# A change to a kernel

A Trainium2 kernel in raw Bass. Each change is traced through the code before it is run; then its result is given, and at the end why.

## The inputs

From the reference program:

~~~python
D_MODEL = 1024
BATCH = 1
SEQ = 256
DEPTH = 2
N_MIXERS = 2
ROPE_THETA = 500000.0
ROT_DIM = 16
Q_BLOCK = 128
NORM_EPS = 1e-6
NEG_INF = -1e30
DA_HEAD_DIM = 64
DA_V_DIM = 2 * DA_HEAD_DIM
DA_HEADS = D_MODEL // DA_V_DIM
NSA_HEAD_DIM = 64
NSA_HEADS = D_MODEL // NSA_HEAD_DIM
NSA_KV_GROUPS = 2
NSA_HEADS_PER_GROUP = NSA_HEADS // NSA_KV_GROUPS
NSA_CMP_BLOCK = 32
NSA_CMP_STRIDE = 16
NSA_CMP_HIDDEN = 4 * NSA_HEAD_DIM
NSA_SEL_BLOCK = 64
NSA_TOP_N = 16
NSA_WINDOW = 512
NSA_FORCE = 1e4
NSA_IN_DIM = NSA_HEADS * NSA_HEAD_DIM + 6 * NSA_KV_GROUPS * NSA_HEAD_DIM + 3 * NSA_HEADS
MOE_GROUPS = 4
MOE_EXPERTS_PER_GROUP = 8
MOE_EXPERTS = MOE_GROUPS * MOE_EXPERTS_PER_GROUP
MOE_TOP_K = 2
MOE_HIDDEN = D_MODEL // 4
GRID_W = 64
ROPE_THETA_2 = 10000.0
EPS = 1e-6
PLE_DIM = 256
MLA_HEADS = 8
MLA_Q_LORA = 256
MLA_KV_LORA = 128
MLA_NOPE = 64
MLA_ROPE = 32
MLA_V = 64
GLA_HEADS = 4
GLA_DK = 64
GLA_DV = 128
GLA_GATE_RANK = 16
GLA_GATE_NORM = 16.0
GLA_CHUNK = 64
def setup_inputs(seed=0):
    out = dict(first_inputs(seed))
    for name, value in second_inputs(seed + 1).items():
        if name != "x":
            out[name + "_2"] = value
    return out
def setup_inputs(seed=0):
    import zlib
    import numpy as np
    out = dict(_drawn_inputs(seed))
    spreads = {}
    factors = {'diff_lambda': 6.576,
     'diff_subln_g': 3.99,
     'nsa_cmp_pos': 8.0,
     'nsa_cmp_b1': 8.0,
     'moe_b_group': 8.0,
     'moe_b_expert': 6.658,
     'mla_q_norm_2': 8.0,
     'mla_kv_norm_2': 8.0,
     'gla_gate_w_fwd_2': 4.258,
     'gla_gate_b_fwd_2': 8.0,
     'gla_gate_w_bwd_2': 4.289,
     'gla_gate_b_bwd_2': 8.0,
     'gla_norm_2': 8.0,
     'gqa_q_norm_2': 8.0,
     'gqa_k_norm_2': 8.0,
     'ple_gate_b_2': 8.0}
    for name, (base, spread) in spreads.items():
        noise = np.random.default_rng([zlib.crc32(name.encode()), seed]).standard_normal(out[name].shape)
        drawn = base * np.exp(spread * noise) if base else spread * noise
        out[name] = __import__('jax').numpy.asarray(drawn.astype(out[name].dtype))
    for name, factor in factors.items():
        out[name] = (out[name] * factor).astype(out[name].dtype)
    return out
~~~

## The kernel

This version passes the check below. Parts that the changes do not touch are left out, as marked.

~~~python
import math
from contextlib import ExitStack
import numpy as np
import concourse.bass as bass
from concourse import mybir
F32 = mybir.dt.float32
BF16 = mybir.dt.bfloat16
I32 = mybir.dt.int32
U32 = mybir.dt.uint32
ALU = mybir.AluOpType
ACT = mybir.ActivationFunctionType
AX = mybir.AxisListType.X
P = 128
T = 256
TT = T // P
D = 1024
C = D // P
EPS = 1e-6
NEG = 1e30
# ... lines 20 to 22 left out
ALPHA = (2.0 * 2) ** 0.25
LAMBDA_INIT = 0.8 - 0.6 * math.exp(-0.3 * 0)
NSA_Q = 1024
NCMP = T // 16 - 1
E1, TOPK, E1_FF = 32, 2, 256
# ... lines 28 to 31 left out
E2, E2_FF = 16, 1024
E2_GROUPS = E2 // 4
assert E1_BLOCKS % 4 == 0 and RING == 12
# ... lines 35 to 41 stand in the diff
                    ("fold", 2 * NCMP), ("cmp_ok", TT * NCMP), ("cmp_bd", 2), ("inv_freq", 1)):
# ... lines 43 to 50 left out
def shape_constants():
    c = np.zeros((P, N_CONST), np.float32)
    def put(name, a):
        at, n = CONST[name]
        c[:a.shape[0], at:at + n] = a
# ... lines 56 to 61 left out
        return r
# ... lines 63 to 68 stand in the diff
    put("rot_mla", rotation(64, 64, 16, P))
    put("before", (i[:, None] < i[None, :]).astype(np.float32))
# ... lines 71 to 96 left out
    put("cos_g", np.tile(cos, (4, 1)))
    put("sin_g", np.tile(sin, (4, 1)))
# ... lines 99 to 105 left out
def program(nc, A, out):
    ctx = ExitStack()
    with ctx:
        sems = {}
        def S(name):
            if name not in sems:
                sems[name] = ctx.enter_context(nc.semaphore(name))
            return sems[name]
        def sb(name, shape, dt=F32):
            return ctx.enter_context(nc.sbuf_tensor(name, shape, dt))
        ps = ctx.enter_context(nc.psum_tensor("ps", [P, 8, 512], F32))
        ring = sb("ring", [P, RING, SLOT])
        cst = sb("cst", [P, N_CONST])
        xT = sb("xT", [P, C, T])
        hT = sb("hT", [P, C, T])
# ... lines 121 to 124 left out
        yT = sb("yT", [P, C, T])
        sqb = sb("sqb", [P, 1024])
# ... lines 127 to 132 left out
        rows1 = sb("rows1", [1, 1100])
        wrb = sb("wr", [P, 2 * C * 52])
# ... lines 135 to 138 left out
        st = sb("st", [P, T])
# ... lines 140 to 146 left out
        Lw = sb("Lw", [P, 4, TT])
        affL = sb("affL", [P, 2, TT, E2 + 4])
# ... lines 149 to 153 left out
        i8 = sb("i8", [P, 2, TT, 8], U32)
        misc = sb("misc", [P, 64])
        eps_col = misc[:, 63:64]
        def K(name, parts=P):
            at, n = CONST[name]
            return cst[0:parts, at:at + n]
        ident = K("ident")
        iota = K("iota")
        h_tok = oT[:, :, :].rearrange("p c t -> p (c t)").rearrange("p (a d) -> p a d", a=TT)
        h_tokk = oT[:, :, :].rearrange("p c t -> p (c t)").rearrange("p (a k q) -> p a k q", a=TT, k=C)
# ... lines 164 to 171 left out
        sq = kT[:, :, :].rearrange("p c t -> p (c t)")
        rowsA = qT[:, 0:2, :].rearrange("p c t -> p (c t)")[:, 0:3 * P].rearrange("p (a n) -> p a n", a=3)
        posi = yT[:, 2, :].bitcast(I32)
        wr = [wrb[:, C * 36 * m:C * 36 * m + C * 36].rearrange("p (k n) -> p k n", k=C) for m in range(2)]
# ... lines 176 to 179 left out
        def psf(b, n=1, rows=slice(0, P)):
            return ps[rows, b:b + n, :].rearrange("p b n -> p (b n)")
# ... lines 182 to 190 left out
        LAM0, GB0, RB0 = 0, 256, 768
# ... lines 192 to 203 left out
        def job(W, k, cols, mm, evac, new=True, last=True, need=None, eng="act"):
# ... lines 205 to 214 left out
        def mm_V(src, k, cols, c0=0, n=None):
# ... lines 216 to 228 left out
        def pair_dst(buf, s):
            return buf[:, 2 * s:2 * s + 2, :].rearrange("p c t -> p (c t)")
# ... lines 231 to 353 left out
        for tt in range(TT):
# ... lines 355 to 405 left out
        span = {a: range(ph[a], ph[b]) for a, b in zip(phases, phases[1:])}
# ... lines 407 to 412 left out
        def finished(j):
# ... lines 414 to 419 stand in the diff
        cd, sd = cosd[:, 0, :], cosd[:, 1, :]
# ... lines 421 to 473 left out
        def step(kind, pairs, rows, first=True, last=True, out=None, scale=64 ** -0.5, coef=None, cmp=None):
# ... lines 475 to 531 left out
        def rtv(first, n, parts=P, **kw):
            v = rt[0:parts, first:first + n]
            return v.rearrange("p (a n) -> p a n", **kw) if kw else v
        rt_lg = rtv(0, 72, a=TT)
        rt_g8, rt_m8, rt_oh4 = rtv(72, 16, a=TT), rtv(88, 16, a=TT), rtv(104, 8, a=TT)
        rt_le, rt_L = rtv(112, 64, a=TT), rtv(304, 64, a=TT)
        rt_oh = rt[:, 176:304].rearrange("p (b a n) -> p b a n", b=2, a=TT)
        rt_c, rt_e, rt_t8 = rtv(432, 20), rtv(452, 8), rtv(460, 8, 32)
        rt_nblk, rt_nblkB, rt_base, rt_cmp = rtv(468, 1, 32), rtv(470, P, 32), rtv(600, 35), rtv(640, E1_SPILL, 32)
        rt_rank, rt_over, rt_at = rtv(820, 64, a=TT), rtv(884, 32), rtv(980, 64, a=TT)
        rt_selT, rt_m8e = rtv(700, T, E2), rtv(960, 8, E2)
        rt_new, rt_count = rtv(740, E1_SPILL, 1), rtv(800, E1_SPILL, 1)
        def rt_sel(n):
            return rtv(368, TT * n, a=TT)
# ... lines 546 to 668 left out
        def _(pe):
# ... lines 670 to 672 left out
            def tr(dst, src, k=P):
                return nc.tensor.transpose(dst, src, ident[0:k, 0:k])
            def project(js):
                for j in js:
                    jb = jobs[j]
                    chunked = jb["need"] and jb["need"][0] == "h_ready"
                    if isinstance(jb["need"], tuple) and not chunked:
                        pe.wait_ge(S(jb["need"][0]), jb["need"][1])
                    if jb["new"]:
                        slot_in(jb["slot"])
                    if j >= 2:
                        await_need(pe, ("job", j - 2))
                    for x, grp in enumerate(jb["mm"](slot_view(jb["slot"], jb["k"], jb["cols"]), j % 2)):
                        for i, (o, l, r, *flags) in enumerate(grp):
                            if chunked and x == 0:
                                pe.wait_ge(S("h_ready"), C * (jb["need"][1] - 1) + i + 1)
                            start, stop = flags or (i == 0, i == len(grp) - 1)
                            last = mmul(o, l, r, start=start, stop=stop)
                    last.then_inc(S(finished(j)[0]), 1)
                    after(j)
# ... lines 693 to 735 left out
            def partition_norms(b):
# ... lines 737 to 753 stand in the diff
# ... lines 754 to 773 left out
            def attention(name):
# ... lines 775 to 810 left out
                def values(x):
# ... lines 812 to 816 left out
                    if x["causal"]:
# ... lines 818 to 820 left out
                        for u, r in enumerate(x["rows"]):
                            last = mmul(ps[r, b, P:T], x["pairs"][u][2][1], pt[:, u, T:T + P], start=False, stop=done,
                                        skip_group_check=True)
# ... lines 824 to 856 left out
                values(xs[-1])
# ... lines 858 to 864 stand in the diff
                mmul(ps[:, 5, 0:n], K("before"), sel[:, 0, :], start=True, stop=True)
# ... lines 866 to 915 stand in the diff
                        last = mmul(ps[:, 4 + k // 4, P * (k % 4):P * (k % 4) + P], h_tokk[:, tt, k, :],
                                    Dg[:, tt, :], start=(tt == 0), stop=(tt == 1))
                return last
            def experts1(m):
# ... lines 920 to 968 left out
                pe.wait_ge(S("tok_ready"), m + 1)
# ... lines 970 to 984 stand in the diff
# ... lines 985 to 990 left out
            def experts2(m, part):
                first, groups, ff = E2_PARTS[part][0], len(E2_PARTS[part]), E2_FF
# ... lines 993 to 998 left out
                if part == 0:
                    pe.wait_ge(S("tok_ready"), m + 1)
                    pe.wait_ge(S("D_ready"), x0 + 1)
                    gather(range(C)).then_inc(S("xg_mm"), 1)
                before = gate_jobs(m - 2, part - 1) if part else span[f"value{m - 2}"]
# ... lines 1004 to 1056 left out
            def gla_stage():
# ... lines 1058 to 1098 left out
                for h in range(4):
                    r, c = slice(64 * (h % 2), 64 * (h % 2) + 64), h // 2
                    for tt in range(TT):
                        o0 = T * (h // 2) + P * tt
                        for d in range(2):
                            mmul(ps[:, 6 + h % 2, o0:o0 + P], gv[:, tt, P * h:P * h + P],
                                 at[d][:, 4 * (h % 2) + 2 * (h // 2) + tt, :], start=(d == 0), stop=False,
                                 skip_group_check=True)
# ... lines 1107 to 1125 left out
            pe.wait_ge(S("lam_ready"), 1)
# ... lines 1127 to 1133 stand in the diff
            for b in range(2 * ADA_FIRST):
                last = tr(ps[:, 3, P * b:P * b + P], ada_rows01[:, P * b:P * b + P])
# ... lines 1136 to 1149 left out
            ada_columns(range(0, 6), (2, 3, 0))
# ... lines 1151 to 1158 stand in the diff
            norm(2)
# ... lines 1160 to 1176 left out
            for tt in range(TT):
                for c in range(C):
                    o0 = 2 * NCMP * (C * tt + c)
                    last = mmul(ps[:, 4, o0:o0 + 2 * NCMP], qT[:, c, P * tt:P * tt + P],
                                kcmp[:, c // 4, :, :].rearrange("p e n -> p (e n)"), start=True, stop=True)
            last.then_inc(S("sc_mm"), 1)
# ... lines 1183 to 1190 stand in the diff
            rope_limit[0] = r_even
# ... lines 1192 to 1196 left out
            attention("mla")
# ... lines 1198 to 1205 stand in the diff
                if part < len(GATE_PARTS):
# ... lines 1207 to 1215 left out
                    ropes_until(r_odd + s)
# ... lines 1217 to 1224 stand in the diff
                if part < len(GATE_PARTS):
# ... lines 1226 to 1228 left out
            pe.wait_ge(S("h_ready"), 9 * C)
            to_tokens(xT, 4)
        @block.scalar
        def _(act):
            func = nc.scalar.activation
            chain = [0]
            def link(ins):
                chain[0] += 1
                ins.then_inc(S("act_chain"), 1)
                act.wait_ge(S("act_chain"), chain[0])
            def ada_row(x):
                act.wait_ge(S("slot_used"), ada_slot(ADA_FIRST + x, 3) + 1)
                func(ada_rows[x], ps[:, o_user["ada", x] % 2, 0:T], ACT.Copy).then_inc(S("ada_evac"), 1)
            def evacuate(js):
                for j in js:
# ... lines 1244 to 1258 stand in the diff
                dst = hT if n < 4 else xT
                for c in range(C):
# ... lines 1261 to 1268 left out
                    else:
                        l, which = (n - 5) // 2, "ln1" if n % 2 else "ln2"
# ... lines 1271 to 1278 stand in the diff
                    srcs, need = pns[i][0], pns[i][4]
                    await_need(act, need)
# ... lines 1281 to 1293 left out
            def attention(name):
# ... lines 1295 to 1332 left out
                        after(i - 2)
# ... lines 1334 to 1357 stand in the diff
            def experts1(m):
                n0, ff, x0 = slot_moe[m], E1_FF, E1_HALVES * m
                def gathered(at, bank):
                    act.wait_ge(S("e1_xg_mm"), x0 + at + 1)
                    half = at % 2
                    func(xpair[at // 2 % 2][:, 4 * half:4 * half + 4, :].rearrange("p k s -> p (k s)"), psf(bank, 2),
# ... lines 1364 to 1374 stand in the diff
                    for h in range(2):
                        func(Yg[:, 512 * h:512 * h + 512], ps[:, 6 + h, :], ACT.Copy).then_inc(S(f"e1_Y{h}"), 1)
            def experts2(m, part):
                first, groups, ff = E2_PARTS[part][0], len(E2_PARTS[part]), E2_FF
                g0, x0, n0, per = moe_g0[m] + first, gather_g0[m] + first, slot_part[m, part], 12 * (ff // 256)
                xf = xg[:, :, :].rearrange("p k s -> p (k s)")
                if part == 0:
                    act.wait_ge(S("xg_mm"), x0 + 1)
                    func(xf, psf(4, 2), ACT.Copy).then_inc(S("xg_ready"), 1)
                with act.Fori(0, groups) as i:
                    act.wait_ge(S("C_mm"), i + (g0 + 1))
                    func(Cg[:, :], ps[:, 6, 0:T], ACT.Copy).then_inc(S("C_ready"), 1)
                    act.wait_ge(S("slot_used"), per * i + (n0 + 2 * per // 3))
                    func(sg[:, :], psf(0, 2), ACT.Silu).then_inc(S("sg_ready"), 1)
                    act.wait_ge(S("xg_mm"), i + (x0 + 2))
                    func(xf, psf(4, 2), ACT.Copy).then_inc(S("xg_ready"), 1)
# ... lines 1391 to 1428 left out
            param(rows1[0:1, LAM0:LAM0 + 256], A["diff_lambda"].rearrange("l a d -> l (a d)"))
# ... lines 1430 to 1436 stand in the diff
            act.wait_ge(S("cpad_zero"), 1)
            func(cpad[:, :, 0], colsA[:, 1, 0:8], ACT.Silu).then_inc(S("cpad_ready"), 1)
            act.wait_ge(S("lam_sum"), 1)
            func(misc[0:1, 4:6], misc[0:1, 2:4], ACT.Exp).then_inc(S("lam_exp"), 1)
# ... lines 1441 to 1445 left out
            func(ada_rows01, ps[:, 0, :], ACT.Copy).then_inc(S("ada_evac"), 1)
# ... lines 1447 to 1449 left out
            func(pTall[:, :, :, :].rearrange("p l k t -> p (l k t)"), psf(5, 2), ACT.Copy).then_inc(S("pT_ready"), 1)
            evacuate(span["diff"][4:])
# ... lines 1452 to 1458 stand in the diff
            evacuate(range(ph["nsa"], nsa_w2))
# ... lines 1460 to 1463 left out
            for m in range(2):
                for g in range(2):
                    src = ps[:, 6, 64 + 32 * m + NCMP * g:64 + 32 * m + NCMP * g + NCMP]
# ... lines 1467 to 1472 left out
            func(vt[:, 0:512], ps[:, 7, :], ACT.Copy).then_inc(S("vt_ready"), 1)
            act.wait_ge(S("sc_sub"), 1)
            for tt in range(TT):
                last = func(PC[:, tt, :, 0:NCMP], PC[:, tt, :, 0:NCMP], ACT.Exp, scale=0.125)
# ... lines 1477 to 1483 stand in the diff
            evacuate(range(ph["even"], ev_uq))
            partition_norms(1)
            evacuate(range(ev_uq, ph["even_out"]))
# ... lines 1487 to 1496 stand in the diff
                    evacuate(gate_jobs(0, part))
            norm(6)
# ... lines 1499 to 1508 stand in the diff
                    evacuate(gate_jobs(1, part))
# ... lines 1510 to 1516 stand in the diff
            chain = [0]
            def link(ins):
                chain[0] += 1
# ... lines 1520 to 1537 stand in the diff
                dve.wait_ge(S("h_ready"), C * (n + 1))
            rope_at = [0]
            def ropes_until(end):
                while rope_at[0] < end:
# ... lines 1542 to 1552 left out
                    V.tensor_tensor(b3, b3, t3, ALU.add).then_inc(S("rope_done"), 1)
# ... lines 1554 to 1622 left out
            def residual(name, gate=None):
                for j in span[name]:
# ... lines 1625 to 1631 left out
                    else:
                        last = V.scalar_tensor_tensor(pair_dst(xT, s), pair_dst(xT, s), ALPHA, ps[:, j % 2, :],
# ... lines 1634 to 1690 stand in the diff
                over = rt_over.rearrange("p (o n) -> p o n", o=1).to_broadcast([P, TT, E1])
                link(V.scalar_tensor_tensor(rt_rank, rt_rank, float(BLK), over, ALU.is_ge, ALU.mult))
                link(V.tensor_tensor(rt_at, rt_at, rt_rank, ALU.add))
# ... lines 1694 to 1701 stand in the diff
# ... lines 1702 to 1710 left out
# ... lines 1711 to 1716 stand in the diff
                lg = ps[:, 4, 0:128].rearrange("p (a n) -> p a n", a=TT)[:, :, 0:E2]
                link(V.tensor_reduce(rt_c[:, 4:6], lg, AX, ALU.max))
                V.tensor_scalar(rt_c[:, 0:2], rt_c[:, 4:6], -1.0, None, ALU.mult).then_inc(S("amax_ready"), 1)
                dve.wait_ge(S("asum_ready"), m - 1)
                link(V.reciprocal(rt_c[:, 4:6], rt_c[:, 2:4]))
                for tt in range(TT):
# ... lines 1723 to 1736 stand in the diff
                link(V.scalar_tensor_tensor(affL[:, 1, :, 0:E2], rk, 1.0, sel, ALU.add, ALU.mult))
# ... lines 1738 to 1744 left out
            def combine1(g):
                at = K("slot_col")[:, g:g + 1]
                link(V.scalar_tensor_tensor(rtmp[:, :], rows_of[:, 0, :], at, rows_of[:, 1, :], ALU.is_equal, ALU.mult))
                V.tensor_tensor(Cgb[:, g % 2, :], rtmp[:, 0:T], rtmp[:, T:2 * T], ALU.add).then_inc(S("e1_C"), 1)
            def experts1(m):
# ... lines 1750 to 1752 left out
                dve.wait_ge(S("lr_ready"), m + 1)
# ... lines 1754 to 1766 left out
                dve.wait_ge(S("e1_y_mm"), m + 1)
# ... lines 1768 to 1775 stand in the diff
                    io = iota[:, 0:32].rearrange("p (o s) -> p o s", o=1).to_broadcast([P, 4, 32])
# ... lines 1777 to 1781 left out
            def experts2(m, part):
                first, groups, ff = E2_PARTS[part][0], len(E2_PARTS[part]), E2_FF
# ... lines 1784 to 1787 left out
                with dve.Fori(0, groups) as i:
# ... lines 1789 to 1799 left out
                    V.tensor_tensor(hid, sg[:, :], psf(2, 2), ALU.mult).then_inc(S("hid_ready"), 1)
                    dve.wait_ge(S("hT_mm"), i + (g0 + 1))
                    V.tensor_copy(hidT[:, 0:ff // P, :].rearrange("p c s -> p (c s)"),
                                  psf(4, 2)[:, 0:ff]).then_inc(S("hidT_ready"), 1)
                    dve.wait_ge(S("y_mm"), i + (g0 + 1))
                    dve.wait_ge(S("y_added"), i + (g0 + m - 1))
                    V.tensor_tensor(yT[:, :, :].rearrange("p c t -> p (c t)"), yT[:, :, :].rearrange("p c t -> p (c t)"),
                                    psf(0, 4), ALU.add).then_inc(S("y_added"), 1)
# ... lines 1808 to 1810 left out
            def embedding(m, part):
                for a in GATE_PARTS[part]:
                    dve.wait_ge(S("proj_evac"), acts_before[ph[f"gate{m - 2}"] + a] + 1)
                    link(V.tensor_tensor(pair_dst(kT, a), pair_dst(kT, a), pair_dst(hT, a), ALU.mult))
# ... lines 1815 to 1823 stand in the diff
                    V.scalar_tensor_tensor(la[d].rearrange("p a n -> p (a n)"), psf(4 + d), 0.0, lnb[d],
                                           ALU.min, ALU.subtract).then_inc(S("la_ready"), 1)
# ... lines 1826 to 2054 left out
~~~

## The check

Each version is built for the chip and then run in the instruction-level simulator with its race detector on. The run must end, and the outputs must be finite and agree with the reference within bounds. A version can fail by a data race, a semaphore race, a deadlock, NaN or inf, wrong values, a read of memory that it has not written, or a refusal by the build. The simulator fills memory that was never written with NaN and refuses most reads of bytes that still belong to an earlier tile.

## Change 1, to the kernel above

~~~diff
--- before.py
+++ after.py
@@ -35,7 +35,7 @@
 CONST = {}
 def _layout():
     at = 0
-    for name, n in (("ident", P), ("ones", P), ("ones64", P), ("rot16", P), ("rot64", P), ("rot_mla", P),
+    for name, n in (("ident", P), ("ones", P), ("mean", P), ("ones64", P), ("rot16", P), ("rot64", P), ("rot_mla", P),
                     ("before", P), ("tri_f", P), ("tri_b", P), ("iota", P), ("slots", 2 * P), ("tri_neg", P),
                     ("slot_col", E1_GROUPS), ("spill", E1), ("first", E1), ("pair", E1_GROUPS // 2),
                     ("cos_m", T), ("sin_m", T), ("cos_g", T), ("sin_g", T),
@@ -63,6 +63,7 @@
     i = np.arange(P)
     put("ident", np.eye(P, dtype=np.float32))
     put("ones", np.ones((P, P), np.float32))
+    put("mean", np.full((P, P), 1.0 / D, np.float32))
     put("ones64", (i[:, None] // 64 == i[None, :] // 64).astype(np.float32))
     put("rot16", rotation(64, 0, ROT_DIM // 2, P))
     put("rot64", rotation(64, 0, 32, P))
@@ -414,6 +415,14 @@
             return ("slot_used", jobs[j]["slot"] + 1) if jobs[j]["last"] else ("job_part", part_no[j] + 1)
         def evacuated(j):
             return ("proj_evac", acts_before[j] + 1) if jobs[j]["eng"] == "act" else ("res_evac", res_no[j] + 1)
+        def x_pair(n, a):
+            if n == 0:
+                return "x_turned", a + 1
+            if n % 2 == 0:
+                return "x_summed", 4 * (n // 2 - 1) + a + 1
+            return evacuated(span[{1: "diff_out", 3: "nsa_out", 5: "even_out", 7: "odd_out"}[n]][a])
+        def tok_bank(tt):
+            return 2 + 4 * tt
         def await_need(eng, need):
             name, value = evacuated(need[1]) if need[0] == "job" else need
             eng.wait_ge(S(name), value)
@@ -737,17 +746,34 @@
                 pn_sums(b)
                 for i in pn_batch[b]:
                     pn_spread(i)
-            def norm(n):
+            def square_sum(n, a):
+                pe.wait_ge(S("sq_ready"), 4 * n + a + 1)
+                for c in (2 * a, 2 * a + 1):
+                    last = mmul(ps[:, 2, 0:T], K("ones"), sq[:, T * c:T * c + T], start=(c == 0), stop=(c == C - 1))
+                if a == 3:
+                    last.then_inc(S("sq_mm"), 1)
+            def mean_sum(n, a):
+                pe.wait_ge(S(x_pair(n, a)[0]), x_pair(n, a)[1])
+                for c in (2 * a, 2 * a + 1):
+                    last = mmul(ps[:, 3, 0:T], K("mean"), xT[:, c, :], start=(c == 0), stop=(c == C - 1))
+                if a == 3:
+                    last.then_inc(S("mean_mm"), 1)
+            def norm(n, out=None, fill=()):
+                first = square_sum if n < 5 else mean_sum
+                for a in range(4):
+                    if out:
+                        project([span[out][a]])
+                        if a:
+                            first(n, a - 1)
+                    else:
+                        first(n, a)
+                if out:
+                    first(n, 3)
                 if n >= 5:
-                    pe.wait_ge(S("x_ready"), n + 1)
-                    for c in range(C):
-                        last = mmul(ps[:, 3, 0:T], K("ones"), xT[:, c, :], start=(c == 0), stop=(c == C - 1))
-                    last.then_inc(S("mean_mm"), 1)
-                for c in range(C):
-                    if c % 2 == 0:
-                        pe.wait_ge(S("sq_ready"), 4 * n + c // 2 + 1)
-                    last = mmul(ps[:, 2, 0:T], K("ones"), sq[:, T * c:T * c + T], start=(c == 0), stop=(c == C - 1))
-                last.then_inc(S("sq_mm"), 1)
+                    project(fill[0:1])
+                    for a in range(4):
+                        square_sum(n, a)
+                project(fill[1:2])
             def ada_part(p, dst):
                 for k in range(C):
                     n = ada_slot(p, k // 2)
@@ -858,7 +884,7 @@
             def to_tokens(src, count):
                 for tt in range(TT):
                     for c in range(C):
-                        last = tr(ps[:, 2 * tt + c // 4, P * (c % 4):P * (c % 4) + P], src[:, c, P * tt:P * tt + P])
+                        last = tr(ps[:, tok_bank(tt) + c // 4, P * (c % 4):P * (c % 4) + P], src[:, c, P * tt:P * tt + P])
                 last.then_inc(S("tok_mm"), 1)
             def rank_of(sel, n, m):
                 pe.wait_ge(S("sel_ready"), m + 1)
@@ -866,50 +892,50 @@
                 mmul(ps[:, 5, 64:64 + n], K("ones"), sel[:, 0, :], start=True, stop=False)
                 return mmul(ps[:, 5, 64:64 + n], K("before"), sel[:, 1, :], start=False, stop=True)
             def router(m, src, n):
-                for tt in range(TT):
-                    for k in range(C):
-                        if tt == 0:
-                            pe.wait_ge(S("h_ready"), C * (2 * m + 1) + k + 1)
-                        last = mmul(ps[:, 4, 64 * tt:64 * tt + n], src[:, k, P * tt:P * tt + P], wr[m][:, k, 0:n],
-                                    start=(k == 0), stop=(k == C - 1 and m >= 2))
-                    if m < 2:
-                        last = mmul(ps[:, 4, 64 * tt:64 * tt + n], K("ones", 1), rows1[0:1, RB0 + 36 * m:RB0 + 36 * m + n],
-                                    start=False, stop=True)
+                def logits(tt):
+                    return ps[:, 4, 64 * tt:64 * tt + n]
+                if m < 2:
+                    for tt in range(TT):
+                        mmul(logits(tt), K("ones", 1), rows1[0:1, RB0 + 36 * m:RB0 + 36 * m + n], start=(tt == 0),
+                             stop=False, skip_group_check=True)
+                for k in range(C):
+                    pe.wait_ge(S("h_ready"), C * (2 * m + 1) + k + 1)
+                    for tt in range(TT):
+                        last = mmul(logits(tt), src[:, k, P * tt:P * tt + P], wr[m][:, k, 0:n],
+                                    start=(m >= 2 and k == 0 and tt == 0), stop=(k == C - 1), skip_group_check=True)
                 last.then_inc(S("logits"), 1)
             def route1(m):
                 router(m, hT, 36)
                 to_tokens(hT, m)
                 sel = rt_sel(E1)
-                rank_of(sel, E1, m)
-                mmul(ps[0:32, 5, 128:129], sel[:, 0, :], K("ones")[:, 0:1], start=True, stop=False)
-                mmul(ps[0:32, 5, 128:129], sel[:, 1, :], K("ones")[:, 0:1], start=False, stop=True)\
-                    .then_inc(S("rank_mm"), 1)
+                pe.wait_ge(S("sel_ready"), m + 1)
+                mmul(ps[0:32, 0, 0:1], sel[:, 0, :], K("ones")[:, 0:1], start=True, stop=False)
+                mmul(ps[0:32, 0, 0:1], sel[:, 1, :], K("ones")[:, 0:1], start=False, stop=True)\
+                    .then_inc(S("number_mm"), 1)
+                rank_of(sel, E1, m).then_inc(S("rank_mm"), 1)
                 pe.wait_ge(S("nblk_ready"), m + 1)
-                mmul(ps[:, 6, 0:32], rt_nblkB, K("before")[0:32, 0:32], start=True, stop=True)
-                mmul(ps[:, 6, 32:33], rt_nblkB, K("ones")[0:32, 0:1], start=True, stop=True)
-                mmul(ps[0:32, 6, 34:35], K("before")[0:32, 0:32], rt_nblk, start=True, stop=True)\
+                mmul(ps[:, 1, 0:32], rt_nblkB, K("before")[0:32, 0:32], start=True, stop=True)
+                mmul(ps[:, 1, 32:33], rt_nblkB, K("ones")[0:32, 0:1], start=True, stop=True)
+                mmul(ps[0:32, 1, 34:35], K("before")[0:32, 0:32], rt_nblk, start=True, stop=True)\
                     .then_inc(S("base_mm"), 1)
                 pe.wait_ge(S("cmp_ready"), m + 1)
                 mmul(ps[0:1, 4, 256:256 + E1_SPILL], K("ones")[0:32, 0:1], rt_cmp, start=True, stop=True)\
                     .then_inc(S("count_mm"), 1)
             def route2(m):
                 values = list(span[f"value{m - 2}"])
-                await_need(pe, ("job", values[0] - 1))
                 router(m, xT, 16)
                 to_tokens(xT, m)
-                pe.wait_ge(S("tok_ready"), m + 1)
-                project(values[:1])
                 pe.wait_ge(S("aff_ready"), m - 1)
                 for tt in range(TT):
-                    last = tr(ps[0:E2, 6, P * tt:P * tt + P], affL[:, 0, tt, 0:E2])
+                    last = tr(ps[0:E2, 5, 256 + P * tt:256 + P * tt + P], affL[:, 0, tt, 0:E2])
                 last.then_inc(S("affT_mm"), 1)
-                project(values[1:3])
+                project(values[2:3])
                 pe.wait_ge(S("selT_ready"), m - 1)
                 for tt in range(TT):
-                    last = tr(ps[:, 6, 256 + 16 * tt:272 + 16 * tt], rt_selT[:, P * tt:P * tt + P], k=E2)
+                    last = tr(ps[:, 5, 128 + 16 * tt:144 + 16 * tt], rt_selT[:, P * tt:P * tt + P], k=E2)
                 last.then_inc(S("sel_mm"), 1)
+                rank_of(rt_sel(E2), E2, m).then_inc(S("rank_mm"), 1)
                 project(values[3:])
-                rank_of(rt_sel(E2), E2, m).then_inc(S("rank_mm"), 1)
             def gather(chunks):
                 for k in chunks:
                     for tt in range(TT):
@@ -970,15 +996,16 @@
                 pe.wait_ge(S("e1_D"), E1_GROUPS // 2 * m + 1)
                 gather_half(0, 0)
                 gather_half(1, 6)
-                pe.wait_ge(S("Lw_ready"), m + 1)
-                for a in range(4):
-                    for tt in range(TT):
-                        o0 = T * (a % 2) + P * tt
-                        last = mmul(ps[:, 2 + a // 2, o0:o0 + P], Lw[:, a, tt:tt + 1].to_broadcast([P, P]), ident,
-                                    start=True, stop=True)
-                last.then_inc(S("lr_mm"), 1)
                 for g in range(E1_GROUPS):
                     gate_up(g)
+                    if g == 0:
+                        pe.wait_ge(S("Lw_ready"), m + 1)
+                        for a in range(4):
+                            for tt in range(TT):
+                                o0 = T * (a % 2) + P * tt
+                                last = mmul(ps[:, 2 + a // 2, o0:o0 + P], Lw[:, a, tt:tt + 1].to_broadcast([P, P]), ident,
+                                            start=True, stop=True)
+                        last.then_inc(S("lr_mm"), 1)
                     if g:
                         scatter(g - 1)
                     hidden_T(g)
@@ -1127,7 +1154,7 @@
             mmul(ps[:, 7, 0:1], K("ones", 1), misc[0:1, 8:9], start=True, stop=True).then_inc(S("lam_mm"), 1)
             norm(0)
             pe.wait_ge(S("cpad_ready"), 1)
-            pe.wait_ge(S("x_ready"), 1)
+            pe.wait_ge(S("x_turned"), 4)
             for p in range(ADA_FIRST):
                 ada_part(p, ps[:, 0, T * p:T * p + T])
             pe.wait_ge(S("ada_evac"), 1)
@@ -1151,8 +1178,7 @@
             partition_norms(0)
             pe.wait_ge(S("pn_done"), 4)
             pe.wait_ge(S("mod_ready"), 2)
-            project(span["diff_out"])
-            norm(1)
+            norm(1, "diff_out")
             pe.wait_ge(S("late_params"), 16 * N_LATE)
             route1(0)
             experts1(0)
@@ -1183,8 +1209,7 @@
             attention("nsa")
             pe.wait_ge(S("o_evac"), o_after["nsa"])
             ada_columns(range(6, 10), (2, 3))
-            project(span["nsa_out"])
-            norm(3)
+            norm(3, "nsa_out")
             route1(1)
             experts1(1)
             norm(4)
@@ -1198,8 +1223,7 @@
             gla_stage()
             partition_norms(2)
             pe.wait_ge(S("pn_done"), 8)
-            project(span["even_out"])
-            norm(5)
+            norm(5, "even_out", span["value0"])
             route2(2)
             for part in range(len(E2_PARTS)):
                 experts2(2, part)
@@ -1217,8 +1241,7 @@
             ropes_until(r_end)
             attention("gqa")
             pe.wait_ge(S("o_evac"), o_after["gqa"])
-            project(span["odd_out"])
-            norm(7)
+            norm(7, "odd_out", span["value1"])
             route2(3)
             for part in range(len(E2_PARTS)):
                 experts2(3, part)
@@ -1244,15 +1267,15 @@
                     if jobs[j]["eng"] == "act":
                         act.wait_ge(S(finished(j)[0]), finished(j)[1])
                         jobs[j]["evac"](j % 2).then_inc(S("proj_evac"), 1)
-            def roots(n):
+            def roots(n, fill=()):
                 for a in range(4):
-                    if n >= 5:
-                        act.wait_ge(S("xc_ready"), 4 * (n - 5) + a + 1)
-                    elif a == 0:
-                        act.wait_ge(S("x_ready"), n + 1)
+                    name, value = ("xc_ready", 4 * (n - 5) + a + 1) if n >= 5 else x_pair(n, a)
+                    act.wait_ge(S(name), value)
                     func(sq[:, 512 * a:512 * a + 512], pair_dst(xT, a), ACT.Square).then_inc(S("sq_ready"), 1)
+                evacuate(fill[0:1])
                 act.wait_ge(S("sq_mm"), n + 1)
                 func(st[:, :], ps[:, 2, 0:T], ACT.Sqrt, bias=eps_col, scale=1.0 / D).then_inc(S("std_ready"), 1)
+                evacuate(fill[1:2])
             def gain(n):
                 if n < 2:
                     act.wait_ge(S("gain_ready"), n + 1)
@@ -1271,8 +1294,8 @@
                         last = func(dst[:, c, :], dst[:, c, :], ACT.Identity, scale=col(which + "_g_2", 8 * l + c),
                                     bias=col(which + "_b_2", 8 * l + c))
                     last.then_inc(S("h_ready"), 1)
-            def norm(n):
-                roots(n)
+            def norm(n, fill=()):
+                roots(n, fill)
                 gain(n)
             def partition_norms(b):
                 for i in pn_batch[b]:
@@ -1334,24 +1357,32 @@
                 move(xs[-1])
                 after(len(xs) - 2)
                 after(len(xs) - 1)
+            def tokens(m, tt):
+                if tt == 0:
+                    act.wait_ge(S("tok_mm"), m + 1)
+                last = func(h_tokk[:, tt].rearrange("p k q -> p q k"),
+                            psf(tok_bank(tt), 2).rearrange("p (q k) -> p q k", k=C), ACT.Copy)
+                if tt == 1:
+                    last.then_inc(S("tok_ready"), 1)
             def route1(m):
                 act.wait_ge(S("gmax_ready"), m + 1)
                 for tt in range(TT):
                     last = func(rt_e[:, 4 * tt:4 * tt + 4], rt_lg[:, tt, 0:4], ACT.Exp, bias=rt_c[:, tt:tt + 1],
                                 accum_out=rt_c[:, 2 + tt:3 + tt])
                 last.then_inc(S("gsum_ready"), 1)
+                tokens(m, 0)
                 act.wait_ge(S("v10_ready"), m + 1)
                 func(rt_c[:, 6:8], rt_c[:, 4:6], ACT.Exp).then_inc(S("e1_ready"), 1)
-            def tokens(m):
-                act.wait_ge(S("tok_mm"), m + 1)
-                func(h_tokk.rearrange("p a k q -> p a q k"), psf(0, 4).rearrange("p (a q k) -> p a q k", a=TT, k=C),
-                     ACT.Copy).then_inc(S("tok_ready"), 1)
+                tokens(m, 1)
             def route2(m):
                 act.wait_ge(S("amax_ready"), m - 1)
                 for tt in range(TT):
                     last = func(affL[:, 0, tt, 0:E2], ps[:, 4, 64 * tt:64 * tt + E2], ACT.Exp, bias=rt_c[:, tt:tt + 1],
                                 accum_out=rt_c[:, 2 + tt:3 + tt])
                 last.then_inc(S("asum_ready"), 1)
+                tokens(m, 0)
+                tokens(m, 1)
+                evacuate(span[f"value{m - 2}"][2:])
             def outputs(h, last_slot):
                 act.wait_ge(S("slot_used"), last_slot)
                 func(Yg[:, 512 * h:512 * h + 512], ps[:, 6 + h, :], ACT.Copy).then_inc(S(f"Y_ready{h}"), 1)
@@ -1364,11 +1395,12 @@
                          ACT.Copy).then_inc(S("e1_xg_ready"), 1)
                 gathered(0, 0)
                 gathered(1, 6)
-                act.wait_ge(S("lr_mm"), m + 1)
-                func(sqb[:, :], psf(2, 2), ACT.Copy).then_inc(S("lr_ready"), 1)
                 for g in range(E1_GROUPS):
                     act.wait_ge(S("slot_used"), n0 + 12 * g + 4)
                     func(sg[:, 0:ff], ps[:, 0, 0:ff], ACT.Silu).then_inc(S("e1_sg"), 1)
+                    if g == 0:
+                        act.wait_ge(S("lr_mm"), m + 1)
+                        func(sqb[:, :], psf(2, 2), ACT.Copy).then_inc(S("lr_ready"), 1)
                     if (at := e1_gather_at(g)) is not None:
                         gathered(at, 0)
                     act.wait_ge(S("slot_used"), n0 + 12 * g + 12)
@@ -1430,7 +1462,8 @@
             param(posi, A["positions"].to_broadcast([P, T]))
             assert n_par[0] == N_PARAMS, n_par
             act.wait_ge(S("xT_mm"), 1)
-            func(xT[:, :, :].rearrange("p c t -> p (c t)"), psf(0, 4), ACT.Copy).then_inc(S("x_ready"), 1)
+            for a in range(4):
+                func(pair_dst(xT, a), ps[:, a, :], ACT.Copy).then_inc(S("x_turned"), 1)
             act.wait_ge(S("cols_mm"), 1)
             func(colsA[:, :, :].rearrange("p a n -> p (a n)"), ps[:, 4, 0:384], ACT.Copy).then_inc(S("cols_ready"), 1)
             act.wait_ge(S("cols_ready"), 1)
@@ -1452,7 +1485,6 @@
             attention("diff")
             partition_norms(0)
             norm(1)
-            tokens(0)
             route1(0)
             experts1(0)
             norm(2)
@@ -1477,7 +1509,6 @@
             last.then_inc(S("sc_exp"), 1)
             attention("nsa")
             norm(3)
-            tokens(1)
             route1(1)
             experts1(1)
             norm(4)
@@ -1487,10 +1518,8 @@
             attention("mla")
             gla_stage()
             partition_norms(2)
-            norm(5)
-            tokens(2)
+            norm(5, span["value0"])
             route2(2)
-            evacuate(span["value0"])
             for part in range(len(E2_PARTS)):
                 experts2(2, part)
                 if part < len(GATE_PARTS):
@@ -1499,10 +1528,8 @@
             evacuate(span["odd"])
             partition_norms(3)
             attention("gqa")
-            norm(7)
-            tokens(3)
+            norm(7, span["value1"])
             route2(3)
-            evacuate(span["value1"])
             for part in range(len(E2_PARTS)):
                 experts2(3, part)
                 if part < len(GATE_PARTS):
@@ -1510,7 +1537,7 @@
             norm(8)
             act.wait_ge(S("tok_mm"), 5)
             for tt in range(TT):
-                func(h_tok[:, tt, :], psf(2 * tt, 2), ACT.Copy).then_inc(S("out_ready"), 1)
+                func(h_tok[:, tt, :], psf(tok_bank(tt), 2), ACT.Copy).then_inc(S("out_ready"), 1)
         @block.vector
         def _(dve):
             V = nc.vector
@@ -1520,18 +1547,17 @@
                 ins.then_inc(S("dve_chain"), 1)
                 dve.wait_ge(S("dve_chain"), chain[0])
             def scale(n):
-                def pairs(dst, op):
+                def pairs(dst, by, op):
                     for a in range(4):
-                        b = st[:, :].rearrange("p (o t) -> p o t", o=1).to_broadcast([P, 2, T])
+                        b = by.rearrange("p (o t) -> p o t", o=1).to_broadcast([P, 2, T])
                         yield V.tensor_tensor(dst[:, 2 * a:2 * a + 2, :], xT[:, 2 * a:2 * a + 2, :], b, op)
                 if n >= 5:
                     dve.wait_ge(S("mean_mm"), n - 4)
-                    link(V.tensor_scalar(st[:, :], ps[:, 3, 0:T], 1.0 / D, None, ALU.mult))
-                    for ins in pairs(xT, ALU.subtract):
+                    for ins in pairs(xT, ps[:, 3, 0:T], ALU.subtract):
                         ins.then_inc(S("xc_ready"), 1)
                 dve.wait_ge(S("std_ready"), n + 1)
                 link(V.reciprocal(st[:, :], st[:, :]))
-                for ins in pairs(hT if n < 4 else xT, ALU.mult):
+                for ins in pairs(hT if n < 4 else xT, st[:, :], ALU.mult):
                     ins.then_inc(S("xn_ready"), 1)
             def norm(n):
                 scale(n)
@@ -1634,57 +1660,53 @@
                                                       ALU.mult, ALU.add)
                     last.then_inc(S("res_evac"), 1)
                 dve.wait_ge(S("res_evac"), r + 1)
-                V.memset(misc[:, 60:61], 0.0).then_inc(S("x_ready"), 1)
             def route1(m):
                 for_sel = rt_sel(E1)
+                link(V.memset(rt_g8[:, :, :], -NEG))
                 dve.wait_ge(S("logits"), m + 1)
+                lg = ps[:, 4, 0:128].rearrange("p (a n) -> p a n", a=TT)
+                link(V.tensor_copy(rt_g8[:, :, 0:4], lg[:, :, 0:4]))
                 for tt in range(TT):
-                    V.tensor_copy(rt_lg[:, tt, :], ps[:, 4, 64 * tt:64 * tt + 36])
-                link(V.memset(rt_g8[:, :, :], -NEG))
+                    last = V.max(rt_m8[:, tt, :], rt_g8[:, tt, :])
+                link(last)
+                V.tensor_copy(rt_lg, lg[:, :, 0:36])
+                V.tensor_scalar(rt_c[:, 0:2], rt_m8[:, :, 0], -1.0, None, ALU.mult).then_inc(S("gmax_ready"), 1)
                 for tt in range(TT):
-                    last = V.tensor_copy(rt_g8[:, tt, 0:4], rt_lg[:, tt, 0:4])
+                    last = V.max_index(i8[:, 0, tt, :], rt_m8[:, tt, :], rt_g8[:, tt, :])
+                link(last)
+                link(V.tensor_copy(rt_c[:, 8:10], i8[:, 0, :, 0]))
+                link(V.tensor_tensor(rt_oh4, iota[:, 0:4].rearrange("p (o n) -> p o n", o=1).to_broadcast([P, TT, 4]),
+                                     rt_c[:, 8:10].rearrange("p (a o) -> p a o", o=1).to_broadcast([P, TT, 4]),
+                                     ALU.is_equal))
+                msk = rt_oh4.rearrange("p a (g o) -> p a g o", o=1).to_broadcast([P, TT, 4, 8])
+                lm = rt_le.rearrange("p a (g e) -> p a g e", g=4)
+                link(V.tensor_tensor(lm, rt_lg[:, :, 4:36].rearrange("p a (g e) -> p a g e", g=4), msk, ALU.mult))
+                link(V.tensor_scalar(rt_oh4, rt_oh4, NEG, -NEG, ALU.mult, ALU.add))
+                link(V.tensor_tensor(lm, lm, msk, ALU.add))
+                for tt in range(TT):
+                    last = V.max(rt_m8[:, tt, :], rt_le[:, tt, :])
                 link(last)
                 for tt in range(TT):
-                    link(V.max(rt_m8[:, tt, :], rt_g8[:, tt, :]))
-                    last = V.max_index(i8[:, 0, tt, :], rt_m8[:, tt, :], rt_g8[:, tt, :])
+                    last = V.max_index(i8[:, 1, tt, :], rt_m8[:, tt, :], rt_le[:, tt, :])
+                V.tensor_tensor(rt_c[:, 4:6], rt_m8[:, :, 1], rt_m8[:, :, 0], ALU.subtract).then_inc(S("v10_ready"), 1)
                 link(last)
-                V.tensor_scalar(rt_c[:, 0:2], rt_m8[:, :, 0], -1.0, None, ALU.mult).then_inc(S("gmax_ready"), 1)
-                link(V.tensor_copy(rt_c[:, 8:10], i8[:, 0, :, 0]))
-                for tt in range(TT):
-                    link(V.tensor_scalar(rt_oh4[:, tt, :], iota[:, 0:4], rt_c[:, 8 + tt:9 + tt], None, ALU.is_equal))
-                    msk = rt_oh4[:, tt, :].rearrange("p (g o) -> p g o", o=1).to_broadcast([P, 4, 8])
-                    le = rt_lg[:, tt, 4:36].rearrange("p (g e) -> p g e", g=4)
-                    lm = rt_le[:, tt, :].rearrange("p (g e) -> p g e", g=4)
-                    link(V.tensor_tensor(lm, le, msk, ALU.mult))
-                    link(V.tensor_scalar(rt_oh4[:, tt, :], rt_oh4[:, tt, :], NEG, -NEG, ALU.mult, ALU.add))
-                    link(V.tensor_tensor(lm, lm, msk, ALU.add))
-                    link(V.max(rt_m8[:, tt, :], rt_le[:, tt, :]))
-                    last = V.max_index(i8[:, 1, tt, :], rt_m8[:, tt, :], rt_le[:, tt, :])
-                link(last)
-                V.tensor_tensor(rt_c[:, 4:6], rt_m8[:, :, 1], rt_m8[:, :, 0], ALU.subtract).then_inc(S("v10_ready"), 1)
-                V.tensor_copy(rt_c[:, 10:12], i8[:, 1, :, 0])
-                link(V.tensor_copy(rt_c[:, 12:14], i8[:, 1, :, 1]))
-                for tt in range(TT):
-                    for a in range(2):
-                        link(V.tensor_scalar(rt_oh[:, a, tt, :], iota[:, 0:E1], rt_c[:, 10 + 2 * a + tt:11 + 2 * a + tt],
-                                             None, ALU.is_equal))
+                link(V.tensor_copy(rt_c[:, 10:14].rearrange("p (a t) -> p t a", a=2), i8[:, 1, :, 0:2]))
+                link(V.tensor_tensor(rt_oh.rearrange("p b a n -> p (b a) n"),
+                                     iota[:, 0:E1].rearrange("p (o n) -> p o n", o=1).to_broadcast([P, 4, E1]),
+                                     rt_c[:, 10:14].rearrange("p (a o) -> p a o", o=1).to_broadcast([P, 4, E1]),
+                                     ALU.is_equal))
                 V.tensor_tensor(for_sel, rt_oh[:, 0, :, :], rt_oh[:, 1, :, :], ALU.add).then_inc(S("sel_ready"), 1)
-                dve.wait_ge(S("gsum_ready"), m + 1)
-                dve.wait_ge(S("e1_ready"), m + 1)
-                link(V.tensor_scalar(rt_c[:, 14:16], rt_c[:, 6:8], 1.0, None, ALU.add))
-                link(V.tensor_tensor(rt_c[:, 14:16], rt_c[:, 14:16], rt_c[:, 2:4], ALU.mult))
-                link(V.reciprocal(Lw[:, 2, :], rt_c[:, 14:16]))
-                link(V.tensor_tensor(Lw[:, 3, :], Lw[:, 2, :], rt_c[:, 6:8], ALU.mult))
-                dve.wait_ge(S("rank_mm"), m + 1)
-                link(V.tensor_copy(rt_c[0:32, 16:17], ps[0:32, 5, 128:129]))
+                dve.wait_ge(S("number_mm"), m + 1)
+                link(V.tensor_copy(rt_c[0:32, 16:17], ps[0:32, 0, 0:1]))
                 link(V.tensor_scalar(rt_t8[:, 0:7], iota[0:32, 1:8], float(BLK), rt_c[0:32, 16:17], ALU.mult, ALU.is_lt))
                 link(V.tensor_reduce(rt_nblk, rt_t8[:, 0:7], AX, ALU.add))
                 V.tensor_scalar(rt_nblkB, K("ones")[0:32, :], rt_nblk, None, ALU.mult).then_inc(S("nblk_ready"), 1)
+                dve.wait_ge(S("rank_mm"), m + 1)
                 link(V.tensor_copy(rt_rank, ps[:, 5, 0:128].rearrange("p (a n) -> p a n", a=TT)[:, :, 0:E1]))
                 link(V.tensor_tensor(rt_at, rt_rank, K("first").rearrange("p (o n) -> p o n", o=1)
                                      .to_broadcast([P, TT, E1]), ALU.add))
                 dve.wait_ge(S("base_mm"), m + 1)
-                link(V.tensor_copy(rt_base, ps[:, 6, 0:35]))
+                link(V.tensor_copy(rt_base, ps[:, 1, 0:35]))
                 V.tensor_scalar(rt_cmp, iota[0:32, 0:E1_SPILL], rt_base[0:32, 34:35], None, ALU.is_ge)\
                     .then_inc(S("cmp_ready"), 1)
                 link(V.scalar_tensor_tensor(rt_over, rt_base[:, 0:E1], float(BLK), K("spill"), ALU.mult, ALU.add))
@@ -1694,8 +1716,7 @@
                 for a in range(2):
                     last = V.tensor_tensor(rt_oh[:, a, :, :], rt_oh[:, a, :, :], rt_at, ALU.mult)
                 link(last)
-                V.tensor_reduce(Lw[:, 0:2, :], rt_oh, AX, ALU.add).then_inc(S("Lw_ready"), 1)
-                dve.wait_ge(S("Lw_ready"), m + 1)
+                link(V.tensor_reduce(Lw[:, 0:2, :], rt_oh, AX, ALU.add))
                 link(V.tensor_tensor(Lp[:, :, :, :].rearrange("p b a n -> p (b a) n"),
                                      Lw[:, 0:2, :].rearrange("p b (a o) -> p (b a) o", o=1)
                                      .to_broadcast([P, 2 * TT, E1_GROUPS // 2]),
@@ -1711,6 +1732,12 @@
                 link(V.memset(rt_new[:, 4:5], 1.0))
                 V.scalar_tensor_tensor(ids[0:1, 1, :], iota[0:1, 0:E1_SPILL], rt_base[0:1, 32:33], rt_new,
                                        ALU.is_lt, ALU.mult).then_inc(S("ids_ready"), 1)
+                dve.wait_ge(S("gsum_ready"), m + 1)
+                dve.wait_ge(S("e1_ready"), m + 1)
+                link(V.tensor_scalar(rt_c[:, 14:16], rt_c[:, 6:8], 1.0, None, ALU.add))
+                link(V.tensor_tensor(rt_c[:, 14:16], rt_c[:, 14:16], rt_c[:, 2:4], ALU.mult))
+                link(V.reciprocal(Lw[:, 2, :], rt_c[:, 14:16]))
+                V.tensor_tensor(Lw[:, 3, :], Lw[:, 2, :], rt_c[:, 6:8], ALU.mult).then_inc(S("Lw_ready"), 1)
             def route2(m):
                 V.memset(yT[:, :, :], 0.0).then_inc(S("y_added"), 1)
                 dve.wait_ge(S("logits"), m + 1)
@@ -1723,14 +1750,14 @@
                     last = V.tensor_scalar(affL[:, 0, tt, 0:E2], affL[:, 0, tt, 0:E2], rt_c[:, 4 + tt:5 + tt], None, ALU.mult)
                 last.then_inc(S("aff_ready"), 1)
                 dve.wait_ge(S("affT_mm"), m - 1)
-                link(V.tensor_copy(rt_selT, ps[0:E2, 6, 0:T]))
+                link(V.tensor_copy(rt_selT, ps[0:E2, 5, 256:512]))
                 for r in range(2 * T // E2 // 8):
                     link(V.max(rt_m8e, rt_selT))
                     link(V.match_replace(rt_selT, rt_m8e, rt_selT, -1.0))
                 V.tensor_scalar(rt_selT, rt_selT, 0.0, None, ALU.is_lt).then_inc(S("selT_ready"), 1)
                 dve.wait_ge(S("sel_mm"), m - 1)
                 sel = rt_sel(E2)
-                V.tensor_copy(sel, ps[:, 6, 256:288].rearrange("p (a n) -> p a n", a=TT)).then_inc(S("sel_ready"), 1)
+                V.tensor_copy(sel, ps[:, 5, 128:160].rearrange("p (a n) -> p a n", a=TT)).then_inc(S("sel_ready"), 1)
                 dve.wait_ge(S("sel_ready"), m + 1)
                 dve.wait_ge(S("rank_mm"), m + 1)
                 rk = ps[:, 5, 0:128].rearrange("p (a n) -> p a n", a=TT)[:, :, 0:E2]
@@ -1768,8 +1795,9 @@
                 for c in range(C):
                     last = V.scalar_tensor_tensor(xT[:, c, :], ps[:, 2 + c // 2, T * (c % 2):T * (c % 2) + T],
                                                   mod[:, m, 40 + c:41 + c], xT[:, c, :], ALU.mult, ALU.add)
-                last.then_inc(S("x_ready"), 1)
-                dve.wait_ge(S("x_ready"), 2 * m + 3)
+                    if c % 2:
+                        last.then_inc(S("x_summed"), 1)
+                dve.wait_ge(S("x_summed"), 4 * m + 4)
             def dispatch2(e, link):
                 for tt in range(TT):
                     d3 = Dg[:, tt, :].rearrange("p (j s) -> p j s", j=4)
@@ -1815,9 +1843,10 @@
                     last = V.tensor_tensor(pair_dst(yT, a), pair_dst(yT, a), pair_dst(kT, a), ALU.add)
                 link(last)
             def second_sum(m):
-                V.scalar_tensor_tensor(xT[:, :, :], xT[:, :, :], ALPHA, yT[:, :, :], ALU.mult, ALU.add)\
-                    .then_inc(S("x_ready"), 1)
-                dve.wait_ge(S("x_ready"), 2 * m + 3)
+                for a in range(4):
+                    V.scalar_tensor_tensor(pair_dst(xT, a), pair_dst(xT, a), ALPHA, pair_dst(yT, a), ALU.mult, ALU.add)\
+                        .then_inc(S("x_summed"), 1)
+                dve.wait_ge(S("x_summed"), 4 * m + 4)
             def gla_stage():
                 for d in range(2):
                     dve.wait_ge(S("ln_ready"), d + 1)
~~~

### Trace

1. Hunks in order.
- CONST/shape_constants: new 128-column constant `mean` filled with 1/D.
- Helpers: `x_pair`, `tok_bank` (banks 2,3 and 6,7).
- PE norm: split into `square_sum` (bank 2) and `mean_sum` (bank 3), interleaved with projections and fill jobs.
- to_tokens: banks 0-3 become 2,3,6,7.
- router: bias first, k outer; route1: count in bank 0, bases in bank 1; route2: affT, sel and rank in bank 5, value jobs moved.
- PE/ACT experts1: `lr_mm` moved after gate_up(0).
- ACT: roots wait per pair, fill evacuations, tokens in two halves, x_turned.
- DVE: mean read from PSUM, route1 batched, Lw_ready later, x_summed replaces x_ready.

2. Semaphore counts of `x_pair`. For n=0, four copies increment `x_turned`; values 1..4. For n=2 the value is 4*0+a+1, and the sum of m=0 increments at c=1,3,5,7, then waits 4*m+4=4. n=4: 5..8, m=1 waits 8. n=6: 9..12, m=2 waits 12. n=8: 13..16, m=3 waits 16. All agree. Odd n uses `res_evac` of the matching output job, which DVE increments. A leftover wait on `x_ready` could stand only in omitted lines; none is printed.

3. Does norm(1, "diff_out") deadlock? PE: job 0, job 1, square_sum(1,0), job 2, square_sum(1,1), job 3, square_sum 2 and 3. square_sum(1,0) waits sq_ready 5; ACT gives it after the evacuation of job 0; DVE gives that after job 0 alone. Job 2 waits for the evacuation of job 0. Every edge points backward. Does the first square overwrite a matrix still being read? `sq` is `kT`, now written while jobs 2 and 3 run. The operands of diff_out are in omitted lines; the attention output stands in `oT` as far as printed names show, so no printed line conflicts.

4. Bank 2 in norm(2). DVE's sum reads bank 2+c//2. square_sum(2,0) writes bank 2 after sq_ready 9, which follows x_summed 1, given at c=1, when both reads of bank 2 are complete. DVE then reads banks 3 to 5 while PE writes bank 2. The banks are different, so the collision rule of the Trainium skill's page "PSUM — Partial Sum Buffer" is kept. For norm(0), ACT's four copies precede its squares on the FIFO, so bank 2 is free at sq_ready 1.

5. norm(5) with fill. PE: even_out jobs with mean_sum 0..3 into bank 3, mean_mm, value job 0 into bank 0 or 1, squares into bank 2, sq_mm, value job 1. DVE subtracts `ps[:, 3, 0:T]` broadcast over [P,2,T]: one PSUM input, xT in SBUF, legal. K("mean") already has 1/D. ACT: squares after xc_ready, evacuates value 0, waits sq_mm, takes the root, evacuates value 1. Value 0 is finished by PE before the square sums, and PE's square sums need only the squares; no cycle. Value 2 later awaits value 0, value 3 awaits value 1, both already evacuated. ACT's order 0, 1, then [2:] keeps the `proj_evac` numbers of `acts_before`.

6. Where does value 0's evacuation write? `sq` aliases kT, and embedding has `pair_dst(kT, a), pair_dst(kT, a), pair_dst(hT, a), ALU.mult`, so values and gates occupy kT and hT in some order. If values went to kT, ACT would overwrite sq columns 0..511 with only its own FIFO before it, while square_sum(5,0) may still have to read them: a race. If values go to hT, nothing collides, since n>=4 normalises into xT. The evac lambdas are left out. The same multiply would serve either assignment. This stays open and weighs on the chance. That value jobs need no normalised x is also in omitted lines; `pTall` is loaded early and is their likely operand.

7. Router bits. For m<2, bias at tt=0 has start=True, clearing bank 4 bits on all quadrants; bias at tt=1 starts with clear bits in columns 64..99 and overwrites. Then k=0..7 accumulate on both. For m>=2 the start is at k=0, tt=0; tt=1 overwrites first, then adds. Correct by the bit rule. Was bank 4 still being read at the earlier bias write? sq_ready 4n+4 follows the residuals on DVE and earlier ACT work, so earlier reads by both in-order engines are past.

8. Token banks. to_tokens writes 2,3,6,7 after all h_ready of that norm, hence after the root's read of bank 2 and the mean's read of bank 3. tokens(m,0) reads 2,3 and tokens(m,1) reads 6,7; only the second increments tok_ready, and it completes after the first. Column q*8+k is the same layout as before. experts1 waits tok_ready before writing 6,7; experts2 part 0 waits before gather. The final output uses the same tok_bank.

9. route1 PSUM. Bank 0 count is written after sel_ready; residual reads of bank 0 are over. DVE reads it after number_mm while PE writes rank in bank 5. Bank 1 follows nblk_ready. Bank 4 column 256 follows cmp_ready, long after DVE copied lg. gather into 0,1 follows e1_D, after rt_base.

10. route1 DVE data flow. g8 memset is linked, then copied, maxima linked. rt_lg's copy is not linked, yet gmax_ready sits on a later DVE instruction, and the page "VectorE: DVE Perf Modes" does not make a same-engine read safe; the next rt_lg read comes after several links. `link(last)` after the subtraction attaches to the earlier max_index and is waited for before i8 is copied. rt_c[10:14] as "(a t) -> p t a" gives 10+2a+t, matching the (b a) order of rt_oh. lm and msk have three free dimensions, [2,4,8], within the three 3-D patterns of tensor_tensor. Mask values are le+0 or 0-1e30. Correct.

11. Lw. Lw[:,0:2] is linked before Lp reads it; Lw[:,2:4] comes last and raises Lw_ready. ACT's gsum and e1 need only gmax, v10 and tok_mm, so no cycle. PE waits Lw_ready after gate_up(0). DVE waits lr_ready at the start of experts1; gate_up(0) needs gathered data whose e1_D already preceded lr_mm. ACT's first sg needs PE only. Scatter(0) writes banks 2.. at g=1; combine1 needs rows made from lr, so e1_C follows ACT's read, the scatter wait being omitted.

12. route2 bank 5. affT at 256:512 is copied before selT_ready; sel at 128:160 is copied by the instruction that raises sel_ready, for which rank_of waits. Rank's start clears bits only. gather into 4,5 follows D_ready.

13. Weighing. No printed line gives a certain failure. The riskiest new access is ACT's evacuation of value 0 between the squares and their sums; on the printed lines it is safe only if that destination is not kT, and no printed line closes this. Other new accesses are closed by x_summed, sel_ready, tok_ready and the bank split. The forecast is a pass, with a race through kT as the main alternative.

Verdict before the run: it passes the check (chance of passing: 66 in 100).

### Result

The version passed the check. It also gave the right result on a Trainium2 chip.

## Why change 1 passed

A near version failed with a data race:

~~~text
PsumBankConflict: PSUM bank conflict (core 0): DVE READ(ps) and the earlier PE WRITE(ps) both use PSUM bank 5, partitions 0-31, and nothing orders them: the earlier instruction is PE instruction #755 and engine DVE is only synchronized with PE instructions through #752.
Prior Instruction I-3799 :  PE Matmult out=[dt.float32@ps_set+2624:[[4096, 128], [1, 32]]] in=[dt.float32@rt_set+400:[[1100, 128], [1, 32]], dt.float32@cst_set+896:[[2961, 128], [1, 128]]] start_tensor_calc=False stop_tensor_calc=True tile_size=(128, 128) tile_position=(0, 0)  update:S[rank_mm]++1
[cut]
~~~

From that version to this one:

~~~diff
--- before.py
+++ after.py
@@ -910,12 +910,12 @@
                 sel = rt_sel(E1)
                 pe.wait_ge(S("sel_ready"), m + 1)
-                mmul(ps[0:32, 5, 128:129], sel[:, 0, :], K("ones")[:, 0:1], start=True, stop=False)
-                mmul(ps[0:32, 5, 128:129], sel[:, 1, :], K("ones")[:, 0:1], start=False, stop=True)\
+                mmul(ps[0:32, 0, 0:1], sel[:, 0, :], K("ones")[:, 0:1], start=True, stop=False)
+                mmul(ps[0:32, 0, 0:1], sel[:, 1, :], K("ones")[:, 0:1], start=False, stop=True)\
                     .then_inc(S("number_mm"), 1)
                 rank_of(sel, E1, m).then_inc(S("rank_mm"), 1)
                 pe.wait_ge(S("nblk_ready"), m + 1)
-                mmul(ps[:, 5, 192:224], rt_nblkB, K("before")[0:32, 0:32], start=True, stop=True)
-                mmul(ps[:, 5, 224:225], rt_nblkB, K("ones")[0:32, 0:1], start=True, stop=True)
-                mmul(ps[0:32, 5, 226:227], K("before")[0:32, 0:32], rt_nblk, start=True, stop=True)\
+                mmul(ps[:, 1, 0:32], rt_nblkB, K("before")[0:32, 0:32], start=True, stop=True)
+                mmul(ps[:, 1, 32:33], rt_nblkB, K("ones")[0:32, 0:1], start=True, stop=True)
+                mmul(ps[0:32, 1, 34:35], K("before")[0:32, 0:32], rt_nblk, start=True, stop=True)\
                     .then_inc(S("base_mm"), 1)
                 pe.wait_ge(S("cmp_ready"), m + 1)
@@ -1698,5 +1698,5 @@
                 V.tensor_tensor(for_sel, rt_oh[:, 0, :, :], rt_oh[:, 1, :, :], ALU.add).then_inc(S("sel_ready"), 1)
                 dve.wait_ge(S("number_mm"), m + 1)
-                link(V.tensor_copy(rt_c[0:32, 16:17], ps[0:32, 5, 128:129]))
+                link(V.tensor_copy(rt_c[0:32, 16:17], ps[0:32, 0, 0:1]))
                 link(V.tensor_scalar(rt_t8[:, 0:7], iota[0:32, 1:8], float(BLK), rt_c[0:32, 16:17], ALU.mult, ALU.is_lt))
                 link(V.tensor_reduce(rt_nblk, rt_t8[:, 0:7], AX, ALU.add))
@@ -1707,5 +1707,5 @@
                                      .to_broadcast([P, TT, E1]), ALU.add))
                 dve.wait_ge(S("base_mm"), m + 1)
-                link(V.tensor_copy(rt_base, ps[:, 5, 192:227]))
+                link(V.tensor_copy(rt_base, ps[:, 1, 0:35]))
                 V.tensor_scalar(rt_cmp, iota[0:32, 0:E1_SPILL], rt_base[0:32, 34:35], None, ALU.is_ge)\
                     .then_inc(S("cmp_ready"), 1)
~~~

The near version broke in `route1`, where PE and DVE now overlap. PE raises `number_mm` and goes straight on into `rank_of`, which writes bank 5. DVE meanwhile waits only on `number_mm` before it copies the count. The passing version puts the count in `ps[0:32, 0, 0:1]`, so the copy and the rank matmuls use different banks.

The near version kept the count at `ps[0:32, 5, 128:129]`. Its message names the PE write by `update:S[rank_mm]`; the offset 2624 is 5*512+64. DVE was synchronized through #752, and `rank_of` issues three matmuls, so #752 is likely the one raising `number_mm` and #755 the last of `rank_of`. The DVE reader is not named, but between its waits for `number_mm` and `rank_mm` the count copy is DVE's only PSUM read. Disjoint columns do not help: the PSUM skill page makes the rule bank × 32-partition quadrant, and the message applies it.

The same shape follows. `nblk_ready` is raised before DVE copies `rt_rank` from bank 5, so base matmuls in bank 5 could overlap that copy; bank 1 prevents it. That second pair alone was not run. In the kernel before the change, the count matmuls came after the rank and raised `rank_mm` themselves, DVE read both only then, and the bases had bank 6.

The trace in hindsight. Step 9 decided it: it separates the count in bank 0 from "while PE writes rank in bank 5" and places the bases in bank 1. Recounts agree: `x_summed` 4, 8, 12, 16 in step 2, `sq_ready` 9 in step 4, columns 64..99 in step 7.

Steps 3, 6 and 11 leaned on left-out lines. Step 13 ranked the `kT` doubt above the bank split, the less useful choice, since the near run failed on the split. The clean race check settles for this version that value 0's evacuation does not collide with `sq` and that the omitted scatter wait suffices, though it does not show where the values are written.

To carry over. When one completion signal is split so that a reader starts earlier, check which PSUM bank and quadrant the producer writes next, and whether the reader's bank differs; disjoint columns of one bank are not enough.
